# A change to a kernel

A Trainium2 kernel in Tile. Each change is traced through the code before it is run; then its result is given, and at the end why.

## The inputs

From the reference program:

~~~python
D_MODEL = 2048
BATCH = 1
SEQ = 512
DEPTH = 1
DEC_BATCH = 1
DEC_SEQ = 64
PAST_LEN = 128
CHUNK = 64
N_HEADS = 8
HEAD_DIM = 128
D_SB = N_HEADS * HEAD_DIM
POOL_WINDOWS = (2, 4, 8, 16)
N_POOL_GROUPS = len(POOL_WINDOWS)
D_POOL = 1024
POOL_GROUP = D_POOL // N_POOL_GROUPS
POOL_OUT = D_MODEL // N_POOL_GROUPS
POOL_PAST = max(POOL_WINDOWS) - 1
D_IN = 3 * D_SB + D_POOL + 2 * D_MODEL
D_FF = -(-8 * D_MODEL // (3 * 256)) * 256
DN_ALPHA = (2 * DEPTH) ** 0.25
DN_BETA = (8 * DEPTH) ** -0.25
Q_BLOCK = 128
LN_EPS = 1e-5
kernel_name = "stickbreak_pool_hybrid_stream_step"
_first_inputs = setup_inputs
_narrow_inputs = setup_inputs
~~~

The reference program's inputs, by name, type and shape:

~~~text
x_prompt: float32 [1, 512, 2048]
x_sample: float32 [1, 64, 2048]
c_prompt: float32 [1, 2048]
c_sample: float32 [1, 2048]
cache_k: float32 [1, 1, 8, 128, 128]
cache_v: float32 [1, 1, 8, 128, 128]
state_pool: float32 [1, 1, 15, 1024]
w_ada: float32 [1, 2048, 12288]
b_ada: float32 [1, 12288]
w_in: float32 [1, 2048, 8192]
w_sb_out: float32 [1, 1024, 2048]
w_pool: float32 [1, 4, 256, 512]
pool_scale: float32 [1, 2048]
w_out: float32 [1, 2048, 2048]
ln1_g: float32 [1, 2048]
ln1_b: float32 [1, 2048]
w_gate: float32 [1, 2048, 5632]
w_up: float32 [1, 2048, 5632]
w_down: float32 [1, 5632, 2048]
ln2_g: float32 [1, 2048]
ln2_b: float32 [1, 2048]
~~~

## The kernel

This version passes the check below. Parts that the changes do not touch are left out, as marked.

~~~python
from contextlib import ExitStack
import concourse.bass as bass
import concourse.tile as tile
from concourse import bass_isa, mybir
from concourse._compat import with_exitstack
from concourse.masks import make_identity
F32 = mybir.dt.float32
F32R = mybir.dt.float32r
AF = mybir.ActivationFunctionType
OP = mybir.AluOpType
PSUM = bass.MemoryType.PSUM
P = 128
D = 2048
KT = 16
TP = 512
TS = 64
T = TP + TS
HS = (320, 256)
HOFF = (0, 320)
NH = 8
PAST = 128
DFF = 5632
NF = DFF // P
WINS = (2, 4, 8, 16)
ALPHA = 2.0 ** 0.25
EPS = 1e-5
QSCALE = 128.0 ** -0.5
def split3(ap, a):
    return ap.rearrange("p (a b) -> p a b", a=a)
@with_exitstack
def tile_trunk(ctx, tc, x_prompt, x_sample, c_prompt, c_sample, cache_k, cache_v, state_pool,
# ... lines 32 to 35 left out
    sb = ctx.enter_context(tc.tile_pool(name="sb", bufs=1))
    pp = ctx.enter_context(tc.tile_pool(name="pp", bufs=1, space=PSUM))
    dp = ctx.enter_context(tc.tile_pool(name="dp", bufs=1, space=bass.MemoryType.DRAM))
    ctx.enter_context(tc.manual_schedule())
    w_ada_v = w_ada[0].rearrange("(k p) n -> p k n", p=P)
    w_in_v = w_in[0].rearrange("(k p) n -> p k n", p=P)
# ... lines 42 to 46 left out
    XH = [None, None]
    XL = [[None] * 8, [None] * 8]
    def new_xh(hf, dt=F32R):
        XH[hf] = sb.tile([P, KT, HS[hf]], dt, name="xh", tag=f"xh{hf}")
        return XH[hf]
    def new_xl(hf, i, dt=F32R):
        XL[hf][i] = sb.tile([P, 2, HS[hf]], dt, name="xl", tag=f"xl{hf}_{i}")
        return XL[hf][i]
    def xl(hf, j):
        return XL[hf][j // 2][:, j % 2, :]
    RAW = [sb.tile([P, 2048], F32, name=f"raw{i}") for i in range(3)]
    HI = [sb.tile([P, 2048], F32R, name=f"hi{i}") for i in range(2)]
    LO = [sb.tile([P, 2048], F32R, name=f"lo{i}") for i in range(2)]
    def region(tag, shape, dt=F32):
        return sb.tile(shape, dt, name=tag, tag=tag)
    def f(ap):
        return ap.bitcast(F32)
    MM = [pp.tile([P, 1024], F32, name=f"mm{i}") for i in range(2)]
    AT = [pp.tile([P, 512], F32, name=f"at{i}") for i in range(4)]
    AXD = [dp.tile([P, KT, n], F32, name=f"axd{i}") for i, n in enumerate(HS)]
    ADAD = dp.tile([1, 2, 8192], F32, name="adad")
    ident = sb.tile([P, P], F32, name="ident")
    tri = sb.tile([P, P], F32, name="tri")
    ones = sb.tile([P, P], F32, name="ones")
    vt1 = sb.tile([P, P], F32, name="vt1")
    vt2 = sb.tile([P, 48], F32, name="vt2")
    stT = sb.tile([P, 8, 15], F32, name="stT")
    csil = sb.tile([P, 32], F32, name="csil")
    shsc = sb.tile([P, 2, KT, 2], F32, name="shsc")
    mods = sb.tile([P, 2, 64], F32, name="mods")
    small = sb.tile([P, 48], F32, name="small")
    icnt, nhalf, mv = small[:, 0:15], small[:, 15:16], small[:, 16:20]
    st6 = small[:, 20:44].rearrange("p (a b) -> p a b", a=4)
    c4 = sb.tile([P, 192], F32R, name="c4")
    misc = sb.tile([P, 3072], F32, name="misc")
    class Carve:
        def __init__(self, t, at=0):
            self.t, self.o = t, at
        def __call__(self, n):
            self.o += n
            assert self.o <= self.t.shape[1], self.o
            return self.t[:, self.o - n:self.o]
    def split(hi, lo, src, eng=None):
        nc.scalar.activation(hi, src, AF.Copy)
        (eng or nc.vector).tensor_tensor(lo, src, f(hi), op=OP.subtract)
    class Ring:
        def __init__(self, slots):
            self.slots, self.items, self.done, self.nl, self.nu = slots, [], [], 0, 0
        def add(self, ap):
            self.items.append(ap)
            self.done.append(False)
        def view(self, i):
            kk, cols = self.items[i].shape[1], self.items[i].shape[2]
            return split3(self.slots[i % len(self.slots)][:, :kk * cols], kk)
        def load(self):
            n = len(self.slots)
            while self.nl < len(self.items) and (self.nl < n or self.done[self.nl - n]):
                nc.sync.dma_start(self.view(self.nl), self.items[self.nl])
                self.nl += 1
        def release(self, i):
            self.done[i] = True
            self.load()
        def use(self):
            self.nu += 1
            return self.nu - 1
    class Weights(Ring):
        def __init__(self, slots, pairs, engs=(None,)):
            super().__init__(slots)
            self.ready, self.pairs, self.engs = [], pairs, engs
        def advance(self):
            if self.nu < len(self.items):
                i = self.use()
                raw = self.view(i)
                kk, n = raw.shape[1], raw.shape[1] * raw.shape[2]
                hi, lo = (split3(t[:, :n], kk) for t in self.pairs[i % len(self.pairs)])
                split(hi, lo, raw, nc.gpsimd if fill.bg and fill.bg[0][0] == "mod" else self.engs[i % len(self.engs)])
                self.release(i)
                self.ready.append((hi, lo))
        def take(self, ahead=True):
            depth = len(self.pairs) - 1 if ahead else 1
            while len(self.ready) < depth and self.nu < len(self.items):
                self.advance()
            b = self.ready.pop(0)
            if ahead:
                self.advance()
            return b
    PAIRS = [(HI[t][:, o:o + 1024], LO[t][:, o:o + 1024]) for t in range(2) for o in (0, 1024)]
    q = Weights([RAW[t][:, o:o + 1024] for t in range(2) for o in (0, 1024)], PAIRS)
    qa = Ring([RAW[2][:, 0:1024], RAW[2][:, 1024:2048]])
    class Fill:
        def __init__(self):
            self.n = 0
            self.todo = []
            self.slow = []
            self.bg = []
            self.credit = 0.0
            self.last = 0
            self.rate = 0.2
        def at(self, slot, fn):
            self.todo.append((self.n + slot, fn))
            self.todo.sort(key=lambda e: e[0])
        def tick(self):
            while self.todo and self.todo[0][0] <= self.n:
                self.todo.pop(0)[1]()
            for _ in range(2 if len(self.slow) > 17 else 1):
                if self.slow:
                    self.slow.pop(0)()
            self.step()
            self.n += 1
# ... lines 156 to 170 left out
        def flush_bg(self):
            while self.bg:
                self.bg.pop(0)[2]()
        def flush(self):
            while self.todo:
                self.todo.pop(0)[1]()
        def flush_slow(self):
            while self.slow:
                self.slow.pop(0)()
    fill = Fill()
    state = {"ps": 0}
    def next_ps():
        state["ps"] += 1
        return MM[state["ps"] % 2]
    def reg(ps, slot, hf, n=None):
        n = HS[hf] if n is None else n
        return ps[:, 512 - n:512] if slot == 0 else ps[:, 512:512 + n]
    def mm_steps(outs, wh, wl, col, ks, xk, xs, first=True, last=True):
        n = len(ks)
        for i, k in enumerate(ks):
            s, e = first and i == 0, last and i == n - 1
            cw = slice(col, col + P)
            for o, (xh, xl) in zip(outs, xs):
                nc.tensor.matmul(o, wh[:, k, cw], xh(xk + k), start=s, stop=False)
            for o, (xh, xl) in zip(outs, xs):
                nc.tensor.matmul(o, wh[:, k, cw], xl(xk + k), start=False, stop=False)
            for o, (xh, xl) in zip(outs, xs):
                nc.tensor.matmul(o, wl[:, k, cw], xh(xk + k), start=False, stop=e)
            fill.tick()
    def xsel(hf):
        return (lambda k: XH[hf][:, k, :], lambda k: xl(hf, k))
    XS = [xsel(0), xsel(1)]
    def k16(outs, xs):
        for b in range(2):
            mm_steps(outs, *q.take(), 0, range(8), 8 * b, xs, first=b == 0, last=b == 1)
    def full_tile(ps=None):
        ps = next_ps() if ps is None else ps
        ada_block()
        ada_block()
        k16([reg(ps, 0, 0), reg(ps, 1, 1)], XS)
        return ps[:, 192:768]
    def newton_rsqrt(out, var, n, tmp):
        v, y = tmp
        nc.vector.tensor_scalar_add(v, var, EPS)
        nc.scalar.preload_act_table_set("natural_log_exp_and_others")
        nc.scalar.activation(y, v, AF.Ln)
        nc.scalar.activation(out, y, AF.Exp, scale=-0.5)
        nc.vector.tensor_tensor(y, v, out, op=OP.mult)
        nc.vector.tensor_tensor(y, y, out, op=OP.mult)
        nc.vector.tensor_scalar(y, y, -0.5, 1.5, op0=OP.mult, op1=OP.add)
        nc.vector.tensor_tensor(out, out, y, op=OP.mult)
    def small_rstd(n):
        nc.vector.tensor_scalar_add(mv[:n, 2:3], mv[:n, 1:2], EPS)
        nc.gpsimd.tensor_tensor(mv[:n, 3:4], mv[:n, 2:3], nhalf[:n], op=OP.pow)
    late = {}
    for g in range(32):
        for kb in range(4):
            qa.add(w_ada_v[:, kb * 4:kb * 4 + 4, 4096 + 256 * g:4096 + 256 * g + 256])
    def ada_block():
        if qa.nu == len(qa.items):
            return
        i = qa.use()
        grp, kb = divmod(i, 4)
        raw = qa.view(i)
        acc = split3(late["acc"][grp % 2], 2)
        def madd(k, v):
            s = csil[:, v * 16 + kb * 4 + k:v * 16 + kb * 4 + k + 1]
            if kb == 0 and k == 0:
                nc.vector.tensor_scalar(acc[:, v, :], raw[:, k, :], s, None, op0=OP.mult)
            else:
                nc.vector.scalar_tensor_tensor(acc[:, v, :], raw[:, k, :], s, acc[:, v, :],
                                               op0=OP.mult, op1=OP.add)
            if k == 3 and v == 1:
                qa.release(i)
                if kb == 3:
                    nc.gpsimd.partition_all_reduce(late["red"], late["acc"][grp % 2], P, bass_isa.ReduceOp.add)
                    nc.gpsimd.dma_start(ADAD[:, :, 256 * grp:256 * grp + 256], split3(late["red"][0:1, :], 2)[0:1])
        fill.slow += [lambda k=k, v=v: madd(k, v) for k in range(4) for v in range(2)]
    def add16(v, c0):
        for b in range(2):
            q.add(v[:, 8 * b:8 * b + 8, c0:c0 + P])
    for h in range(1, NH):
        for part in range(3):
            add16(w_in_v, part * 1024 + h * P)
    gcols = {("A", j): 4096 + j * P for j in range(16)}
    gcols.update({("B", j): 6144 + j * P for j in range(16)})
    add16(w_in_v, gcols["B", 0])
    add16(w_in_v, gcols["A", 0])
    add16(w_in_v, gcols["B", 1])
    for hf in range(2):
        for j in range(16):
            q.add(w_sb_v[:, :, j * P:j * P + P])
    GATES = {0: [(1, "A")]}
    GATES.update({g: [(4 * g, "B"), (4 * g, "A")] for g in range(1, 4)})
    GDONE = {(0, "B"), (0, "A"), (1, "B")}
    for g in range(4):
        for c in range(2):
            add16(w_in_v, 3072 + (2 * g + c) * P)
        for j, t in GATES[g]:
            add16(w_in_v, gcols[t, j])
            GDONE.add((j, t))
        q.add(w_pool[0, g].rearrange("(k p) n -> p k n", p=P))
        for j in range(4 * g, 4 * g + 4):
            for t in "BA":
                if (j, t) not in GDONE:
                    add16(w_in_v, gcols[t, j])
    for hf in (1, 0):
        for j in range(16):
            add16(w_out_v, j * P)
    for hf in (1, 0):
# ... lines 281 to 285 left out
    for c in range(2, 11):
        for ft in range(4 * c, 4 * c + 4):
            add16(w_gate_v, ft * P)
            add16(w_up_v, ft * P)
        for hf in range(2 if c == 10 else 1):
            for b in range(8):
                q.add(w_down_v[:, 4 * c:4 * c + 4, b * 256:b * 256 + 256])
    xt0 = new_xh(0, F32).rearrange("p a b -> p (a b)")
    xt1 = new_xh(1, F32).rearrange("p a b -> p (a b)")
    xt2 = region("oc", [P, 5120])
    xtok = [xt0[:, 0:2048], xt0[:, 2048:4096], xt1[:, 0:2048], xt1[:, 2048:4096], xt2[:, 0:2048]]
    ntok = [128, 128, 128, 128, 64]
    cv = Carve(misc)
    t1, t2, t3, zz = cv(128), cv(128), cv(1024), cv(128)
    e4 = small[:, 44:46]
    cv.o = 0
    mu_r, rs_r = cv(576), cv(576)
    cv.o = 1408
    arow = cv(512)
    ut = [cv(576), cv(576)]
    wraw = xt2[:, 4096:4864]
    wsp = region("late", [P, 2, 768], F32R)
    nc.scalar.dma_start(t1[0:96, :], b_ada[0].rearrange("(a b) -> a b", b=P))
    nc.scalar.dma_start(t1[96:112, :], c_prompt[0].rearrange("(a b) -> a b", b=P))
    nc.scalar.dma_start(t1[112:128, :], c_sample[0].rearrange("(a b) -> a b", b=P))
    for i in range(4):
        nc.sync.dma_start(xtok[i], x_prompt[0, 128 * i:128 * i + 128, :])
    nc.sync.dma_start(xtok[4][0:64, :], x_sample[0])
    nc.scalar.dma_start(t2[0:16, :], pool_scale[0].rearrange("(a b) -> a b", b=P))
    nc.scalar.dma_start(t2[16:32, :], ln1_g[0].rearrange("(a b) -> a b", b=P))
    nc.scalar.dma_start(t2[32:48, :], ln1_b[0].rearrange("(a b) -> a b", b=P))
    nc.scalar.dma_start(t3[0:15, :], state_pool[0, 0])
    make_identity(nc, ident)
    nc.gpsimd.memset(ones, 1.0)
    nc.gpsimd.memset(nhalf, -0.5)
    nc.gpsimd.affine_select(out=tri, in_=ones, compare_op=OP.is_gt, fill=0.0, base=0,
                            pattern=[[-1, P]], channel_multiplier=1)
    nc.gpsimd.iota(icnt, pattern=[[1, 15]], base=1, channel_multiplier=0, allow_small_or_imprecise_dtypes=True)
    nc.vector.reciprocal(icnt, icnt)
    nc.gpsimd.memset(zz, 0.0)
    halves = [t[:, o:o + 1024] for t in (RAW[0], RAW[1], RAW[2], xt2[:, 2048:4096]) for o in (0, 1024)]
    q0 = Weights(halves, PAIRS,
                 (None, nc.gpsimd, None, nc.gpsimd, None, None, nc.gpsimd, None))
    for i in range(8):
        for part in range(2):
            for kb in range(4):
                c0 = part * 2048 + i * 256
                q0.add(w_ada_v[:, kb * 4:kb * 4 + 4, c0:c0 + 256])
    def load_w(i):
        v = wraw.rearrange("p (c k n) -> p c k n", c=3, k=2)
        for c in range(3):
            nc.sync.dma_start(v[:, c], w_in_v[:, 2 * i:2 * i + 2, 1024 * c:1024 * c + P])
    q0.load()
    nc.tensor.transpose(AT[3][:, 0:128], t1, ident)
    nc.vector.tensor_copy(vt1, AT[3][:, 0:128])
    nc.scalar.activation(csil, vt1[:, 96:128], AF.Silu)
    c4v = c4[:, 0:64].rearrange("p (k f) -> p f k", f=4)
    csv = split3(csil, 2)
    nc.scalar.activation(c4[:, 64:192], zz, AF.Copy)
    split(c4v[:, 0:2, :], c4v[:, 2:4, :], csv)
    nc.vector.tensor_tensor(e4[0:4, :], ident[0:4, 0:2], ident[0:4, 2:4], op=OP.add)
    axt0 = region("oa", [P, KT, 320])
    axt1 = [region(t, [P, 8, 256]) for t in ("ob0", "ob1")]
    def axt(hf, j, n, a, e):
        return axt0[:, j:j + n, a:e] if hf == 0 else axt1[j // 8][:, j % 8:j % 8 + n, a:e]
    bank = {"n": 0}
    def stats(i):
        n = ntok[i]
        xt = xtok[i][0:n]
        for s in range(4):
            nc.vector.bn_stats(st6[0:n, s, :], xt[:, s * 512:s * 512 + 512])
        nc.vector.bn_aggr(mv[0:n, 0:2], st6[0:n])
        small_rstd(n)
    def xpose(i):
        n = ntok[i]
        t0 = 128 * i if i < 4 else TP
        for b in range(4):
            p = AT[bank["n"] % 4]
            bank["n"] += 1
            for jj in range(4):
                j = 4 * b + jj
                nc.tensor.transpose(p[:, jj * n:jj * n + n], xtok[i][0:n, j * P:j * P + P], ident[0:n, 0:n])
            pv = split3(p[:, 0:4 * n], 4)
            for hf in range(2):
                a, e = max(t0, HOFF[hf]), min(t0 + n, HOFF[hf] + HS[hf])
                if a < e:
                    nc.scalar.activation(axt(hf, 4 * b, 4, a - HOFF[hf], e - HOFF[hf]), pv[:, :, a - t0:e - t0],
                                         AF.Copy, scale=ALPHA)
        p = MM[i % 2]
        nc.tensor.matmul(p[:, 0:n], mv[0:n, 0:1].to_broadcast([n, P]), ident[0:n, 0:n], start=True, stop=True)
        nc.tensor.matmul(p[:, 512:512 + n], mv[0:n, 3:4].to_broadcast([n, P]), ident[0:n, 0:n], start=True, stop=True)
        nc.vector.tensor_scalar(mu_r[:, t0:t0 + n], p[:, 0:n], ALPHA, None, op0=OP.mult)
        nc.vector.tensor_scalar(rs_r[:, t0:t0 + n], p[:, 512:512 + n], 1.0 / ALPHA, None, op0=OP.mult)
    for i in range(5):
        stats(i)
        if i == 0:
            nc.tensor.transpose(AT[3][:, 128:176], t2[0:48, :], ident[0:48, 0:48])
            nc.vector.tensor_copy(vt2, AT[3][:, 128:176])
            for c in range(8):
                nc.tensor.transpose(AT[3][:, 256 + 15 * c:271 + 15 * c], t3[0:15, c * P:c * P + P], ident[0:15, 0:15])
            nc.vector.tensor_copy(stT.rearrange("p a b -> p (a b)"), AT[3][:, 256:376])
        xpose(i)
    PS0 = [(reg(t, 0, 0), reg(t, 1, 1)) for t in MM] + [(AT[0][:, 192:512], AT[1][:, 0:256])]
    SEG = [[(0, 320, 0)], [(0, 192, 0), (192, 256, 1)]]
    def ada_minis(i):
        pm = AT[2 + i % 2][:, 0:8]
        for part in range(2):
            for jj in range(2):
                c = part * 4 + jj * 2
                nc.tensor.matmul(pm[:, c:c + 2], arow[0:4, part * 256 + jj * P:part * 256 + jj * P + P],
                                 e4[0:4, :], start=True, stop=True)
        pv = pm.rearrange("p (s j v) -> p s j v", s=2, j=2)
        for part in range(2):
            b = vt1[:, part * 16 + 2 * i:part * 16 + 2 * i + 2][:, :, None].to_broadcast([P, 2, 2])
            nc.vector.scalar_tensor_tensor(shsc[:, part, 2 * i:2 * i + 2, :], pv[:, part], float(part), b,
                                           op0=OP.add, op1=OP.add)
    def center_x(j):
        for hf in range(2):
            o = HOFF[hf]
            nc.gpsimd.tensor_tensor(ut[j % 2][:, o:o + HS[hf]], axt(hf, j, 1, 0, HS[hf])[:, 0, :],
                                    mu_r[:, o:o + HS[hf]], op=OP.subtract)
    def make_u(i):
        pieces = []
        def scale(j):
            t = ut[j % 2]
            for hf in range(2):
                for a, e, v in SEG[hf]:
                    o = HOFF[hf]
                    nc.vector.scalar_tensor_tensor(t[:, o + a:o + e], t[:, o + a:o + e], shsc[:, 1, j, v:v + 1],
                                                   rs_r[:, o + a:o + e], op0=OP.mult, op1=OP.mult)
                    nc.scalar.activation(XH[hf][:, j, a:e], t[:, o + a:o + e], AF.Identity, bias=shsc[:, 0, j, v:v + 1])
        def low(j):
            t = ut[j % 2]
            for hf in range(2):
                for a, e, v in SEG[hf]:
                    o = HOFF[hf]
                    nc.vector.scalar_tensor_tensor(xl(hf, j)[:, a:e], t[:, o + a:o + e], shsc[:, 0, j, v:v + 1],
                                                   f(XH[hf][:, j, a:e]), op0=OP.add, op1=OP.subtract)
        for hf in range(2):
            if i == 0:
                new_xh(hf)
            new_xl(hf, i)
        return [lambda: scale(2 * i), lambda: scale(2 * i + 1), lambda: low(2 * i), lambda: low(2 * i + 1)]
    def split_w(i):
        split(wsp[:, 0], wsp[:, 1], wraw)
    def prog(i, c, k):
        w = [wsp[:, s].rearrange("p (c k n) -> p c k n", c=3, k=2)[:, c] for s in range(2)]
        mm_steps(PS0[c], w[0], w[1], 0, [k], 2 * i, XS,
                 first=i + k == 0, last=i == 7 and k == 1)
    center_x(0)
    center_x(1)
    for i in range(10):
        ps = AT[2 + i % 2]
        u = []
        if 1 <= i <= 8:
            u = make_u(i - 1)
        for b in range(8):
            if i < 8:
                wh, wl = q0.take()
                part, kb = divmod(b, 4)
                for k in range(4):
                    kk = kb * 4 + k
                    o = ps[:, part * 256:part * 256 + 256]
                    nc.tensor.matmul(o, c4[:, 4 * kk:4 * kk + P], wh[:, k, :], start=kk == 0, stop=False)
                    nc.tensor.matmul(o, c4[:, 4 * kk:4 * kk + P], wl[:, k, :], start=False, stop=kk == 15)
            if i == 0 and b == 2:
                load_w(0)
            if 1 <= i <= 8:
                if b == 0:
                    nc.vector.tensor_copy(arow[0:4, :], AT[2 + (i - 1) % 2][0:4, :])
                if b == 1:
                    ada_minis(i - 1)
                if 2 <= b < 6:
                    u[b - 2]()
                if 4 <= b < 6 and i < 8:
                    center_x(2 * i + b - 4)
            if i >= 2 and b >= 2:
                prog(i - 2, (b - 2) // 2, b % 2)
        if i == 7:
            qa.load()
            q.load()
        if 1 <= i <= 8:
            split_w(i - 1)
            if i < 8:
                load_w(i)
    nc.sync.dma_start(AXD[0], axt0)
    for i in range(2):
        nc.sync.dma_start(AXD[1][:, 8 * i:8 * i + 8, :], axt1[i])
    lt = Carve(region("late", [P, 1536]))
    late["acc"], late["red"] = [lt(512), lt(512)], lt(512)
    nc.scalar.preload_act_table_set("natural_log_exp_and_others")
    o0 = region("oa", [P, 2, 8, 320], F32R)
    o1 = [region(t, [P, 8, 256], F32R) for t in ("ob0", "ob1")]
    ohl = [(o0[:, 0], o0[:, 1]), (o1[0], o1[1])]
    oc = Carve(region("oc", [P, 5120]))
    qT, kT, vT, bA, bB = oc(576), oc(640), oc(640), oc(1408), oc(1408)
    cv = Carve(misc)
    v_tok, k_tok, ckT = cv(640), cv(640), cv(128)
    CK = [cv(128), cv(128)]
    CV = [cv(128), cv(128)]
    cv.o = 0
    sigA = [None, cv(576)]
    cv.o = 640
    sigB = [None, cv(576)]
    y3 = cv(576)
    cv.o = 1920
    sigA[0], sigB[0] = cv(576), cv(576)
    nc.gpsimd.memset(kT[:, 576:640], 0.0)
    nc.gpsimd.memset(vT[:, 576:640], 0.0)
    def load_cache(h):
        nc.gpsimd.dma_start(CK[h % 2], cache_k[0, 0, h])
        nc.gpsimd.dma_start(CV[h % 2], cache_v[0, 0, h])
    CB = [(0, 512), (512, 448), (960, 448)]
    BLK = [(0, 0, 0), (1, 512, 128), (2, 960, 256), (2, 1216, 384)]
    POFF = [0, 512, 960, 1216]
    PBANK = [(0, 0), (1, 0), (2, 0), (2, 256)]
    PASTC, NEWC = 896, 1344
    def bankof(c):
        b = 0 if c < 512 else (1 if c < 960 else 2)
        return b, c - (0, 512, 960)[b]
    def psl(c, n):
        b, o = bankof(c)
        return AT[b][:, o:o + n]
    def attention(h):
        def f_tp1():
            p = AT[3]
            nc.tensor.transpose(p[:, 0:128], CK[h % 2], ident)
            nc.tensor.transpose(p[:, 128:256], kT[:, 512:640], ident)
            nc.tensor.transpose(p[:, 256:384], vT[:, 512:640], ident)
            nc.scalar.activation(ckT, p[:, 0:128], AF.Copy)
            nc.scalar.activation(k_tok[:, 512:640], p[:, 128:256], AF.Copy)
            nc.scalar.activation(v_tok[:, 512:640], p[:, 256:384], AF.Copy)
        def f_tpv():
            p = AT[2]
            for b in range(4):
                nc.tensor.transpose(p[:, b * P:b * P + P], vT[:, b * P:b * P + P], ident)
            nc.scalar.activation(v_tok[:, 0:512], p, AF.Copy)
            nc.gpsimd.dma_start(v_prompt[0, 0, h].rearrange("(b p) d -> p b d", p=P), split3(v_tok[:, 0:512], 4))
            nc.gpsimd.dma_start(v_sample[0, 0, h], v_tok[0:64, 512:640])
        def f_tpk():
            p = AT[3]
            for b in range(4):
                nc.tensor.transpose(p[:, b * P:b * P + P], kT[:, b * P:b * P + P], ident)
            nc.scalar.activation(k_tok[:, 0:512], p, AF.Copy)
            nc.gpsimd.dma_start(k_prompt[0, 0, h].rearrange("(b p) d -> p b d", p=P), split3(k_tok[:, 0:512], 4))
            nc.gpsimd.dma_start(k_sample[0, 0, h], k_tok[0:64, 512:640])
        def f_z(b):
            nc.tensor.matmul(psl(POFF[b], TP - b * P), kT[:, b * P:b * P + P], qT[:, b * P:TP], start=True, stop=True)
        def f_zs():
            nc.tensor.matmul(psl(NEWC, 64), kT[:, 512:640], qT[:, TP:T], start=True, stop=True)
            nc.tensor.matmul(psl(PASTC, 64), ckT, qT[:, TP:T], start=True, stop=True)
# ... lines 537 to 550 left out
        def f_s(b):
            n = TP - b * P
            o = psl(POFF[b], n)
            for b2 in range(b, 4):
                nc.tensor.matmul(o[:, (b2 - b) * P:n], tri if b2 == b else ones, bA[:, POFF[b2]:POFF[b2] + TP - b2 * P],
                                 start=b2 == b, stop=b2 == 3)
        def f_ss():
            nc.tensor.matmul(psl(NEWC, 64), tri, bA[:, NEWC:NEWC + 64], start=True, stop=True)
            nc.tensor.matmul(psl(PASTC, 64), tri, bA[:, PASTC:PASTC + 64], start=True, stop=False)
            nc.tensor.matmul(psl(PASTC, 64), ones, bA[:, NEWC:NEWC + 64], start=False, stop=True)
        def f_w():
            for i, (c, n) in enumerate(CB):
                nc.vector.tensor_tensor(bB[:, c:c + n], bB[:, c:c + n], AT[i][:, 0:n], op=OP.subtract)
            nc.scalar.activation(bB, bB, AF.Exp)
        def f_av():
            for b in range(4):
                nc.tensor.matmul(AT[0][:, b * P:TP], v_tok[:, b * P:b * P + P], bB[:, POFF[b]:POFF[b] + TP - b * P],
                                 start=b == 0, stop=b == 3)
            nc.tensor.matmul(AT[1][:, 0:64], CV[h % 2], bB[:, PASTC:PASTC + 64], start=True, stop=False)
            nc.tensor.matmul(AT[1][:, 0:64], v_tok[:, 512:640], bB[:, NEWC:NEWC + 64], start=False, stop=True)
            for hf, a, n, src in ((0, 0, 320, AT[0][:, 0:320]), (1, 0, 192, AT[0][:, 320:512]),
                                  (1, 192, 64, AT[1][:, 0:64])):
                split(ohl[hf][0][:, h, a:a + n], ohl[hf][1][:, h, a:a + n], src)
        fill.at(1, f_tp1)
        fill.at(1, f_tpv)
        fill.at(3, lambda: f_z(0))
        fill.at(4, lambda: f_z(1))
        fill.at(6, f_tpk)
        fill.at(7, lambda: f_z(2))
        fill.at(7, lambda: f_z(3))
        fill.at(8, f_zs)
        fill.at(8, f_el)
        for i, b in enumerate((0, 1, 2, 3)):
            fill.at(30 + i, lambda b=b: f_s(b))
        fill.at(34, f_ss)
        fill.at(34, f_w)
        fill.at(45, f_av)
        if h + 2 < NH:
            fill.at(47, lambda: load_cache(h + 2))
    load_cache(0)
    load_cache(1)
    for h in range(NH):
        for c, (dst, scale) in enumerate(((qT, QSCALE), (kT[:, 0:576], 1.0), (vT[:, 0:576], 1.0))):
            if h or c < 2:
                ps = full_tile() if h else MM[c][:, 192:768]
                nc.scalar.activation(dst, ps, AF.Copy, scale=scale)
            else:
                nc.scalar.activation(dst[:, 0:320], PS0[2][0], AF.Copy)
                nc.scalar.activation(dst[:, 320:576], PS0[2][1], AF.Copy)
        attention(h)
    ps = full_tile()
    nc.scalar.activation(sigB[0], ps, AF.Copy)
    ps = full_tile()
    nc.scalar.activation(sigA[0], ps, AF.Copy)
    ps = full_tile()
    nc.scalar.activation(sigB[1], ps, AF.Copy)
    MV = [None, None]
    osel = [(lambda k, hf=hf: ohl[hf][0][:, k, :], lambda k, hf=hf: ohl[hf][1][:, k, :]) for hf in range(2)]
    for hf in range(2):
        n = HS[hf]
        def ya_evac(ps, j):
            if j == 0:
                MV[hf] = region("oc" if hf == 0 else "oa", [P, KT, n])
            nc.scalar.activation(MV[hf][:, j:j + 2, :].rearrange("p a b -> p (a b)"), ps[:, 512 - n:512 + n], AF.Copy)
        j0 = 0
        if hf == 0:
            blks = [q.take(False) for _ in range(4)]
            pss = [next_ps(), next_ps()]
            for j in range(4):
                mm_steps([reg(pss[j // 2], j % 2, hf)], *blks[j], 0, range(7), 0, [osel[hf]], last=False)
            fill.flush()
            for j in range(4):
                mm_steps([reg(pss[j // 2], j % 2, hf)], *blks[j], 0, range(7, 8), 0, [osel[hf]], first=False)
                if j < 3:
                    q.advance()
                if j % 2:
                    ya_evac(pss[j // 2], j - 1)
            j0 = 4
        for j in range(j0, 16, 2):
            ada_block()
            ps = next_ps()
            for s in range(2):
                mm_steps([reg(ps, s, hf)], *q.take(), 0, range(8), 0, [osel[hf]])
            ya_evac(ps, j)
    dhl = region("ob0", [P, 2, 2, 576], F32R)
    DH, DL = dhl[:, 0], dhl[:, 1]
    ob = Carve(region("ob1", [P, 2104]))
    pb, sw = ob(606), [ob(606), ob(606)]
    tail, pout = ob(30), ob(256)
    dsel = [(lambda k, hf=hf: DH[:, k, HOFF[hf]:HOFF[hf] + HS[hf]],
             lambda k, hf=hf: DL[:, k, HOFF[hf]:HOFF[hf] + HS[hf]]) for hf in range(2)]
    yts = [sw[0][:, 0:576], sw[1][:, 0:576], pb[:, 0:576], y3]
    nc.scalar.activation(sigB[0], sigB[0], AF.Sigmoid)
    nc.scalar.activation(sigA[0], sigA[0], AF.Sigmoid)
    nc.scalar.activation(sigB[1], sigB[1], AF.Sigmoid)
    def pool_channel(g, c, ps):
        win = WINS[g]
        ct = 2 * g + c
        nc.scalar.activation(pb[:, 15:527], ps[:, 0:512], AF.Copy)
        nc.scalar.activation(pb[:, 542:606], ps[:, 512:576], AF.Copy)
        nc.gpsimd.memset(pb[:, 0:15], 0.0)
        nc.vector.tensor_copy(pb[:, 527:542], stT[:, ct, :])
        nc.vector.tensor_copy(tail[:, 0:15], pb[:, 512:527])
        nc.vector.tensor_copy(tail[:, 15:30], pb[:, 591:606])
        s, w, i = pb, 1, 0
        while w < win:
# ... lines 657 to 661 left out
        nc.vector.scalar_tensor_tensor(d[:, 0:512], s[:, 15:527], 1.0 / win, pb[:, 15:527],
                                       op0=OP.mult, op1=OP.subtract)
        nc.vector.scalar_tensor_tensor(d[:, 512:576], s[:, 542:606], 1.0 / win, pb[:, 542:606],
                                       op0=OP.mult, op1=OP.subtract)
        nc.vector.tensor_tensor(s[:, 15:14 + win], s[:, 15:14 + win], icnt[:, 0:win - 1], op=OP.mult)
        nc.vector.tensor_tensor(d[:, 0:win - 1], s[:, 15:14 + win], pb[:, 15:14 + win], op=OP.subtract)
        split(DH[:, c, :], DL[:, c, :], d[:, 0:576])
        def outs():
            nc.tensor.transpose(AT[3][0:30, 0:128], tail, ident)
            po = pout[0:30, (ct % 2) * P:(ct % 2) * P + P]
            nc.vector.tensor_copy(po, AT[3][0:30, 0:128])
            nc.gpsimd.dma_start(pool_prompt[0, 0, :, ct * P:ct * P + P], po[0:15, :])
            nc.gpsimd.dma_start(pool_sample[0, 0, :, ct * P:ct * P + P], po[15:30, :])
        fill.at(6, outs)
    def gate(j, t):
        ps = full_tile()
        nc.scalar.activation((sigA if t == "A" else sigB)[j % 2], ps, AF.Sigmoid)
    mt = misc[:, 1792:1920]
    mb = small[:, 44:46]
    def make_mb():
        nc.vector.tensor_reduce(mb[:, 0:1], vt2[:, 32:48], axis=mybir.AxisListType.X, op=OP.add)
        nc.tensor.matmul(AT[2][:, 0:1], ones, mb[:, 0:1], start=True, stop=True)
        nc.vector.tensor_scalar(vt2[:, 32:48], vt2[:, 32:48], AT[2][:, 0:1], None, op0=OP.subtract)
        nc.vector.tensor_scalar(mb[:, 1:2], AT[2][:, 0:1], ALPHA, None, op0=OP.mult)
    def load_mods():
        nc.gpsimd.dma_start(mt, ADAD.rearrange("o v (t n) -> (o v t) n", n=P))
    def make_mods():
        nc.tensor.transpose(AT[0][:, 0:128], mt, ident)
        bb = vt1[:, 32:96][:, None, :].to_broadcast([P, 2, 64])
        nc.vector.tensor_tensor(mods, split3(AT[0][:, 0:128], 2), bb, op=OP.add)
        nc.vector.tensor_scalar_add(mods[:, :, 32:48], mods[:, :, 32:48], 1.0)
    nc.gpsimd.memset(ones, 1.0 / D)
    fill.at(12, make_mb)
    for g in range(4):
        for c in range(2):
            ps = full_tile()
            pool_channel(g, c, ps)
        for j, t in GATES[g]:
# ... lines 700 to 714 left out
        for jj in range(4):
            j = 4 * g + jj
            y = yts[jj]
            if g == 3 and jj == 2:
                fill.flush_slow()
                load_mods()
            if g == 3 and jj == 3:
                fill.at(8, make_mods)
            if (j, "B") not in GDONE:
                gate(j, "B")
            nc.gpsimd.tensor_tensor(y, y, sigB[j % 2], op=OP.mult)
            if (j, "A") not in GDONE:
                gate(j, "A")
            for hf in range(2):
                m = MV[hf][:, j, :]
                sl = slice(HOFF[hf], HOFF[hf] + HS[hf])
                nc.vector.tensor_tensor(m, m, sigA[j % 2][:, sl], op=OP.mult)
                (nc.vector if j >= 14 else nc.gpsimd).tensor_tensor(m, m, y[:, sl], op=OP.add)
    fill.flush()
    def modv(kind, j, v):
        c = {"g1": 0, "sh2": 16, "sc2": 32, "g2": 48}[kind] + j
        return mods[:, v, c:c + 1]
    cv = Carve(misc)
    axb = [cv(640), cv(640)]
    cv.o = 2048
    SR = [cv(320), cv(256)]
    s1_t = cv(320)
    cv.o = 1280
    nwt = [cv(320), cv(320)]
    lt = Carve(region("late", [P, 1536]))
    s2_t, rs_t, sqt = lt(320), lt(320), [lt(320), lt(320)] + nwt
    def load_ax(hf, j2):
        n = HS[hf]
        nc.gpsimd.dma_start(split3(axb[j2 % 2][:, 0:2 * n], 2), AXD[hf][:, 2 * j2:2 * j2 + 2, :])
    load_ax(1, 0)
    load_ax(1, 1)
    def split_m(hf, k4):
        nc.scalar.activation(XH[hf][:, k4:k4 + 4, :], MV[hf][:, k4:k4 + 4, :], AF.Copy)
        for k2 in (k4, k4 + 2):
            nc.vector.tensor_tensor(XL[hf][k2 // 2], MV[hf][:, k2:k2 + 2, :], f(XH[hf][:, k2:k2 + 2, :]),
                                    op=OP.subtract)
    for k4 in range(0, 16, 4):
        split_m(1, k4)
        fill.bg.append(("v", 1.6, lambda k4=k4: split_m(0, k4)))
    R0 = region("oa", [P, KT, 320])
    R1 = [region(t, [P, 8, 256]) for t in ("ob0", "ob1")]
    def res(hf, j):
        return R0[:, j, :] if hf == 0 else R1[j // 8][:, j % 8, :]
    def ln_chain(hf):
        n = HS[hf]
# ... lines 765 to 768 left out
        def pe(*pairs):
            def go():
                for src, dst in pairs:
                    nc.tensor.matmul(dst, ones, src, start=True, stop=True)
            steps.append(("pe", 0, go))
        def st(cost, f, kind="v"):
            steps.append((kind, cost, f))
        def acc(eng, s, j, t):
            if j == 0:
                eng.tensor_copy(s, t)
            else:
                eng.tensor_tensor(s, s, t, op=OP.add)
        def center(j):
            x, t = res(hf, j), sqt[j % 4][:, 0:n]
            nc.vector.tensor_tensor(x, x, mean, op=OP.subtract)
            nc.scalar.activation(t, x, AF.Square)
            acc(nc.gpsimd, s2, j, t)
        def affine(j):
            x, t = res(hf, j), sqt[j % 4][:, 0:n]
            nc.vector.scalar_tensor_tensor(x, x, vt2[:, 16 + j:17 + j], rs, op0=OP.mult, op1=OP.mult)
            nc.scalar.activation(x, x, AF.Identity, bias=vt2[:, 32 + j:33 + j])
            nc.scalar.activation(t, x, AF.Square)
            acc(nc.gpsimd, s2, j, t)
            if j:
                acc(nc.vector, s1, j - 1, res(hf, j - 1))
            if j == 15:
                acc(nc.vector, s1, j, x)
        def rstd2():
            t = sqt[0][:, 0:n]
            nc.scalar.activation(t, mean, AF.Square)
            nc.vector.tensor_tensor(t, var, t, op=OP.subtract)
            newton_rsqrt(rs, t, n, nw)
# ... lines 801 to 826 left out
    for hf in (1, 0):
# ... lines 828 to 849 left out
    def down_evac(hf, j, o):
        for a, e, v in SEG[hf]:
            x = res(hf, j)[:, a:e]
            nc.vector.scalar_tensor_tensor(x, o[:, a:e], modv("g2", j, v), x, op0=OP.mult, op1=OP.add)
    cv = Carve(misc)
    sgh = [cv(320), cv(320)]
    hth = [cv(320), cv(320)]
    cv = Carve(misc)
    sgf = [cv(576), cv(576)]
    htf = [cv(576), cv(576)]
    for hf in (1, 0):
# ... lines 861 to 881 left out
    def bcast(v):
        return bass.AP(tensor=v.tensor, offset=v.offset, ap=[[0, P], [1, D]])
# ... lines 884 to 905 left out
    ABANK = AT
    MBANK = [MM[i][:, 512 * s:512 * s + 512] for i in range(2) for s in range(2)]
# ... lines 908 to 949 left out
_INS = ['x_prompt', 'x_sample', 'c_prompt', 'c_sample', 'cache_k', 'cache_v', 'state_pool',
        'w_ada', 'b_ada', 'w_in', 'w_sb_out', 'w_pool', 'pool_scale', 'w_out', 'ln1_g', 'ln1_b',
        'w_gate', 'w_up', 'w_down', 'ln2_g', 'ln2_b']
_OUTS = [((1, 512, 2048), 'float32'), ((1, 64, 2048), 'float32'),
         ((1, 1, 8, 512, 128), 'float32'), ((1, 1, 8, 512, 128), 'float32'), ((1, 1, 15, 1024), 'float32'),
         ((1, 1, 8, 64, 128), 'float32'), ((1, 1, 8, 64, 128), 'float32'), ((1, 1, 15, 1024), 'float32')]
def kernel(**inputs):
# ... lines 957 to 963 left out
    for name in _INS:
        a = _np.ascontiguousarray(inputs[name])
        arrays[f"in_{name}_dram"] = a
        args.append(nc.dram_tensor(f"in_{name}_dram", a.shape, _mybir.dt.from_np(a.dtype), kind="ExternalInput").ap())
    for i, (shape, dtype) in enumerate(_OUTS):
        dt = _mybir.dt.from_np(_np.dtype(dtype))
        args.append(nc.dram_tensor(f"out_{i}_dram", shape, dt, kind="ExternalOutput").ap())
# ... lines 971 to 975 left out
~~~

## The check

Each version is built for the chip and then run in the instruction-level simulator with its race detector on. The run must end, and the outputs must be finite and agree with the reference within bounds. A version can fail by a data race, a semaphore race, a deadlock, NaN or inf, wrong values, a read of memory that it has not written, or a refusal by the build. The simulator fills memory that was never written with NaN and refuses most reads of bytes that still belong to an earlier tile. Tile gives a tile its slot at its first write; tiles of one tag take their slots in the order in which the code first writes them, while other ready work may be reordered; a deadlock over slots is found when the kernel is built.

## Change 1, to the kernel above

~~~diff
--- before.py
+++ after.py
@@ -66,19 +66,16 @@
     AXD = [dp.tile([P, KT, n], F32, name=f"axd{i}") for i, n in enumerate(HS)]
     ADAD = dp.tile([1, 2, 8192], F32, name="adad")
     ident = sb.tile([P, P], F32, name="ident")
-    tri = sb.tile([P, P], F32, name="tri")
-    ones = sb.tile([P, P], F32, name="ones")
     vt1 = sb.tile([P, P], F32, name="vt1")
     vt2 = sb.tile([P, 48], F32, name="vt2")
     stT = sb.tile([P, 8, 15], F32, name="stT")
     csil = sb.tile([P, 32], F32, name="csil")
-    shsc = sb.tile([P, 2, KT, 2], F32, name="shsc")
     mods = sb.tile([P, 2, 64], F32, name="mods")
     small = sb.tile([P, 48], F32, name="small")
     icnt, nhalf, mv = small[:, 0:15], small[:, 15:16], small[:, 16:20]
     st6 = small[:, 20:44].rearrange("p (a b) -> p a b", a=4)
-    c4 = sb.tile([P, 192], F32R, name="c4")
-    misc = sb.tile([P, 3072], F32, name="misc")
+    c4 = region("to", [P, 256], F32R)
+    misc = sb.tile([P, 2880], F32, name="misc")
     class Carve:
         def __init__(self, t, at=0):
             self.t, self.o = t, at
@@ -185,17 +182,17 @@
     def reg(ps, slot, hf, n=None):
         n = HS[hf] if n is None else n
         return ps[:, 512 - n:512] if slot == 0 else ps[:, 512:512 + n]
-    def mm_steps(outs, wh, wl, col, ks, xk, xs, first=True, last=True):
+    def mm_steps(outs, wh, wl, col, ks, xk, xs, first=True, last=True, join=(), hold=()):
         n = len(ks)
         for i, k in enumerate(ks):
             s, e = first and i == 0, last and i == n - 1
             cw = slice(col, col + P)
-            for o, (xh, xl) in zip(outs, xs):
-                nc.tensor.matmul(o, wh[:, k, cw], xh(xk + k), start=s, stop=False)
+            for u, (o, (xh, xl)) in enumerate(zip(outs, xs)):
+                nc.tensor.matmul(o, wh[:, k, cw], xh(xk + k), start=s and u not in join, stop=False)
             for o, (xh, xl) in zip(outs, xs):
                 nc.tensor.matmul(o, wh[:, k, cw], xl(xk + k), start=False, stop=False)
-            for o, (xh, xl) in zip(outs, xs):
-                nc.tensor.matmul(o, wl[:, k, cw], xh(xk + k), start=False, stop=e)
+            for u, (o, (xh, xl)) in enumerate(zip(outs, xs)):
+                nc.tensor.matmul(o, wl[:, k, cw], xh(xk + k), start=False, stop=e and u not in hold)
             fill.tick()
     def xsel(hf):
         return (lambda k: XH[hf][:, k, :], lambda k: xl(hf, k))
@@ -254,7 +251,6 @@
             add16(w_in_v, part * 1024 + h * P)
     gcols = {("A", j): 4096 + j * P for j in range(16)}
     gcols.update({("B", j): 6144 + j * P for j in range(16)})
-    add16(w_in_v, gcols["B", 0])
     add16(w_in_v, gcols["A", 0])
     add16(w_in_v, gcols["B", 1])
     for hf in range(2):
@@ -299,12 +295,13 @@
     t1, t2, t3, zz = cv(128), cv(128), cv(1024), cv(128)
     e4 = small[:, 44:46]
     cv.o = 0
-    mu_r, rs_r = cv(576), cv(576)
+    rs_r, arow = cv(576), cv(512)
     cv.o = 1408
-    arow = cv(512)
+    shsc = cv(64).rearrange("p (s k v) -> p s k v", s=2, v=2)
+    cv.o = 1536
     ut = [cv(576), cv(576)]
-    wraw = xt2[:, 4096:4864]
-    wsp = region("late", [P, 2, 768], F32R)
+    wraw = xt2[:, 4096:5120]
+    wsp = region("late", [P, 2, 1024], F32R)
     nc.scalar.dma_start(t1[0:96, :], b_ada[0].rearrange("(a b) -> a b", b=P))
     nc.scalar.dma_start(t1[96:112, :], c_prompt[0].rearrange("(a b) -> a b", b=P))
     nc.scalar.dma_start(t1[112:128, :], c_sample[0].rearrange("(a b) -> a b", b=P))
@@ -316,25 +313,22 @@
     nc.scalar.dma_start(t2[32:48, :], ln1_b[0].rearrange("(a b) -> a b", b=P))
     nc.scalar.dma_start(t3[0:15, :], state_pool[0, 0])
     make_identity(nc, ident)
-    nc.gpsimd.memset(ones, 1.0)
     nc.gpsimd.memset(nhalf, -0.5)
-    nc.gpsimd.affine_select(out=tri, in_=ones, compare_op=OP.is_gt, fill=0.0, base=0,
-                            pattern=[[-1, P]], channel_multiplier=1)
     nc.gpsimd.iota(icnt, pattern=[[1, 15]], base=1, channel_multiplier=0, allow_small_or_imprecise_dtypes=True)
     nc.vector.reciprocal(icnt, icnt)
     nc.gpsimd.memset(zz, 0.0)
     halves = [t[:, o:o + 1024] for t in (RAW[0], RAW[1], RAW[2], xt2[:, 2048:4096]) for o in (0, 1024)]
     q0 = Weights(halves, PAIRS,
-                 (None, nc.gpsimd, None, nc.gpsimd, None, None, nc.gpsimd, None))
+                 (None, nc.gpsimd) * 4)
     for i in range(8):
         for part in range(2):
             for kb in range(4):
                 c0 = part * 2048 + i * 256
                 q0.add(w_ada_v[:, kb * 4:kb * 4 + 4, c0:c0 + 256])
     def load_w(i):
-        v = wraw.rearrange("p (c k n) -> p c k n", c=3, k=2)
-        for c in range(3):
-            nc.sync.dma_start(v[:, c], w_in_v[:, 2 * i:2 * i + 2, 1024 * c:1024 * c + P])
+        v = wraw.rearrange("p (c k n) -> p c k n", c=4, k=2)
+        for c, c0 in enumerate((0, 1024, 2048, gcols["B", 0])):
+            nc.sync.dma_start(v[:, c], w_in_v[:, 2 * i:2 * i + 2, c0:c0 + P])
     q0.load()
     nc.tensor.transpose(AT[3][:, 0:128], t1, ident)
     nc.vector.tensor_copy(vt1, AT[3][:, 0:128])
@@ -356,6 +350,7 @@
             nc.vector.bn_stats(st6[0:n, s, :], xt[:, s * 512:s * 512 + 512])
         nc.vector.bn_aggr(mv[0:n, 0:2], st6[0:n])
         small_rstd(n)
+        nc.vector.tensor_scalar(xt, xt, mv[0:n, 0:1], None, op0=OP.subtract)
     def xpose(i):
         n = ntok[i]
         t0 = 128 * i if i < 4 else TP
@@ -372,9 +367,7 @@
                     nc.scalar.activation(axt(hf, 4 * b, 4, a - HOFF[hf], e - HOFF[hf]), pv[:, :, a - t0:e - t0],
                                          AF.Copy, scale=ALPHA)
         p = MM[i % 2]
-        nc.tensor.matmul(p[:, 0:n], mv[0:n, 0:1].to_broadcast([n, P]), ident[0:n, 0:n], start=True, stop=True)
         nc.tensor.matmul(p[:, 512:512 + n], mv[0:n, 3:4].to_broadcast([n, P]), ident[0:n, 0:n], start=True, stop=True)
-        nc.vector.tensor_scalar(mu_r[:, t0:t0 + n], p[:, 0:n], ALPHA, None, op0=OP.mult)
         nc.vector.tensor_scalar(rs_r[:, t0:t0 + n], p[:, 512:512 + n], 1.0 / ALPHA, None, op0=OP.mult)
     for i in range(5):
         stats(i)
@@ -385,8 +378,13 @@
                 nc.tensor.transpose(AT[3][:, 256 + 15 * c:271 + 15 * c], t3[0:15, c * P:c * P + P], ident[0:15, 0:15])
             nc.vector.tensor_copy(stT.rearrange("p a b -> p (a b)"), AT[3][:, 256:376])
         xpose(i)
-    PS0 = [(reg(t, 0, 0), reg(t, 1, 1)) for t in MM] + [(AT[0][:, 192:512], AT[1][:, 0:256])]
+        if i >= 2:
+            q0.advance()
+    PS0 = [(MM[0][:, 192:512], MM[0][:, 512:768]), (MM[1][:, 192:512], MM[0][:, 768:1024]),
+           (AT[0][:, 0:320], MM[1][:, 512:768]), (AT[1][:, 0:320], MM[1][:, 768:1024])]
     SEG = [[(0, 320, 0)], [(0, 192, 0), (192, 256, 1)]]
+    for t in MM:
+        nc.tensor.matmul(t[:, 512:1024], zz, zz[:, None, :].to_broadcast([P, 4, P]), start=True, stop=False)
     def ada_minis(i):
         pm = AT[2 + i % 2][:, 0:8]
         for part in range(2):
@@ -399,11 +397,6 @@
             b = vt1[:, part * 16 + 2 * i:part * 16 + 2 * i + 2][:, :, None].to_broadcast([P, 2, 2])
             nc.vector.scalar_tensor_tensor(shsc[:, part, 2 * i:2 * i + 2, :], pv[:, part], float(part), b,
                                            op0=OP.add, op1=OP.add)
-    def center_x(j):
-        for hf in range(2):
-            o = HOFF[hf]
-            nc.gpsimd.tensor_tensor(ut[j % 2][:, o:o + HS[hf]], axt(hf, j, 1, 0, HS[hf])[:, 0, :],
-                                    mu_r[:, o:o + HS[hf]], op=OP.subtract)
     def make_u(i):
         pieces = []
         def scale(j):
@@ -411,7 +404,7 @@
             for hf in range(2):
                 for a, e, v in SEG[hf]:
                     o = HOFF[hf]
-                    nc.vector.scalar_tensor_tensor(t[:, o + a:o + e], t[:, o + a:o + e], shsc[:, 1, j, v:v + 1],
+                    nc.vector.scalar_tensor_tensor(t[:, o + a:o + e], axt(hf, j, 1, a, e)[:, 0, :], shsc[:, 1, j, v:v + 1],
                                                    rs_r[:, o + a:o + e], op0=OP.mult, op1=OP.mult)
                     nc.scalar.activation(XH[hf][:, j, a:e], t[:, o + a:o + e], AF.Identity, bias=shsc[:, 0, j, v:v + 1])
         def low(j):
@@ -429,49 +422,61 @@
     def split_w(i):
         split(wsp[:, 0], wsp[:, 1], wraw)
     def prog(i, c, k):
-        w = [wsp[:, s].rearrange("p (c k n) -> p c k n", c=3, k=2)[:, c] for s in range(2)]
+        w = [wsp[:, s].rearrange("p (c k n) -> p c k n", c=4, k=2)[:, c] for s in range(2)]
         mm_steps(PS0[c], w[0], w[1], 0, [k], 2 * i, XS,
-                 first=i + k == 0, last=i == 7 and k == 1)
-    center_x(0)
-    center_x(1)
-    for i in range(10):
+                 first=i + k == 0, last=i == 7 and k == 1,
+                 join=(1,), hold=() if c % 2 else (1,))
+    def arow_copy(i):
+        nc.vector.tensor_copy(arow[0:4, :], AT[2 + i % 2][0:4, :])
+    PROG = [(c, k) for c in range(4) for k in range(2)]
+    for i in range(8):
         ps = AT[2 + i % 2]
-        u = []
-        if 1 <= i <= 8:
-            u = make_u(i - 1)
+        u = make_u(i - 1) if i else []
         for b in range(8):
-            if i < 8:
-                wh, wl = q0.take()
-                part, kb = divmod(b, 4)
-                for k in range(4):
-                    kk = kb * 4 + k
-                    o = ps[:, part * 256:part * 256 + 256]
-                    nc.tensor.matmul(o, c4[:, 4 * kk:4 * kk + P], wh[:, k, :], start=kk == 0, stop=False)
-                    nc.tensor.matmul(o, c4[:, 4 * kk:4 * kk + P], wl[:, k, :], start=False, stop=kk == 15)
+            wh, wl = q0.take()
+            part, kb = divmod(b, 4)
+            for k in range(4):
+                kk = kb * 4 + k
+                o = ps[:, part * 256:part * 256 + 256]
+                nc.tensor.matmul(o, c4[:, 4 * kk:4 * kk + P], wh[:, k, :], start=kk == 0, stop=False)
+                nc.tensor.matmul(o, c4[:, 4 * kk:4 * kk + P], wl[:, k, :], start=False, stop=kk == 15)
             if i == 0 and b == 2:
                 load_w(0)
-            if 1 <= i <= 8:
+            if i:
                 if b == 0:
-                    nc.vector.tensor_copy(arow[0:4, :], AT[2 + (i - 1) % 2][0:4, :])
-                if b == 1:
+                    arow_copy(i - 1)
+                if b == 2:
                     ada_minis(i - 1)
-                if 2 <= b < 6:
-                    u[b - 2]()
-                if 4 <= b < 6 and i < 8:
-                    center_x(2 * i + b - 4)
-            if i >= 2 and b >= 2:
-                prog(i - 2, (b - 2) // 2, b % 2)
-        if i == 7:
-            qa.load()
-            q.load()
-        if 1 <= i <= 8:
+                if 3 <= b < 7:
+                    u[b - 3]()
+            if i >= 2:
+                prog(i - 2, *PROG[b])
+        if i:
             split_w(i - 1)
-            if i < 8:
-                load_w(i)
+            load_w(i)
+    qa.load()
+    q.load()
+    arow_copy(7)
+    for b in range(2):
+        prog(6, *PROG[b])
+    ada_minis(7)
+    u = make_u(7)
+    for b in range(2, 8):
+        prog(6, *PROG[b])
+        if b < 6:
+            u[b - 2]()
+    split_w(7)
+    for c, k in PROG:
+        prog(7, c, k)
     nc.sync.dma_start(AXD[0], axt0)
     for i in range(2):
         nc.sync.dma_start(AXD[1][:, 8 * i:8 * i + 8, :], axt1[i])
-    lt = Carve(region("late", [P, 1536]))
+    to = region("to", [P, 256])
+    tri, ones = to[:, 0:P], to[:, P:2 * P]
+    nc.gpsimd.memset(ones, 1.0)
+    nc.gpsimd.affine_select(out=tri, in_=ones, compare_op=OP.is_gt, fill=0.0, base=0,
+                            pattern=[[-1, P]], channel_multiplier=1)
+    lt = Carve(region("late", [P, 2048]))
     late["acc"], late["red"] = [lt(512), lt(512)], lt(512)
     nc.scalar.preload_act_table_set("natural_log_exp_and_others")
     o0 = region("oa", [P, 2, 8, 320], F32R)
@@ -480,15 +485,13 @@
     oc = Carve(region("oc", [P, 5120]))
     qT, kT, vT, bA, bB = oc(576), oc(640), oc(640), oc(1408), oc(1408)
     cv = Carve(misc)
-    v_tok, k_tok, ckT = cv(640), cv(640), cv(128)
+    k_tok, v_tok, ckT = cv(640), cv(640), cv(128)
+    CV = [cv(128), cv(128)]
     CK = [cv(128), cv(128)]
-    CV = [cv(128), cv(128)]
     cv.o = 0
+    sigB = [None, cv(576)]
     sigA = [None, cv(576)]
-    cv.o = 640
-    sigB = [None, cv(576)]
     y3 = cv(576)
-    cv.o = 1920
     sigA[0], sigB[0] = cv(576), cv(576)
     nc.gpsimd.memset(kT[:, 576:640], 0.0)
     nc.gpsimd.memset(vT[:, 576:640], 0.0)
@@ -591,15 +594,15 @@
     load_cache(1)
     for h in range(NH):
         for c, (dst, scale) in enumerate(((qT, QSCALE), (kT[:, 0:576], 1.0), (vT[:, 0:576], 1.0))):
-            if h or c < 2:
-                ps = full_tile() if h else MM[c][:, 192:768]
-                nc.scalar.activation(dst, ps, AF.Copy, scale=scale)
+            if h:
+                nc.scalar.activation(dst, full_tile(), AF.Copy, scale=scale)
             else:
-                nc.scalar.activation(dst[:, 0:320], PS0[2][0], AF.Copy)
-                nc.scalar.activation(dst[:, 320:576], PS0[2][1], AF.Copy)
+                nc.scalar.activation(dst[:, 0:320], PS0[c][0], AF.Copy, scale=scale)
+                nc.scalar.activation(dst[:, 320:576], PS0[c][1], AF.Copy, scale=scale)
+                if c == 2:
+                    nc.vector.tensor_copy(sigB[0][:, 0:320], PS0[3][0])
+                    nc.vector.tensor_copy(sigB[0][:, 320:576], PS0[3][1])
         attention(h)
-    ps = full_tile()
-    nc.scalar.activation(sigB[0], ps, AF.Copy)
     ps = full_tile()
     nc.scalar.activation(sigA[0], ps, AF.Copy)
     ps = full_tile()
@@ -615,6 +618,8 @@
         j0 = 0
         if hf == 0:
             blks = [q.take(False) for _ in range(4)]
+            ada_block()
+            ada_block()
             pss = [next_ps(), next_ps()]
             for j in range(4):
                 mm_steps([reg(pss[j // 2], j % 2, hf)], *blks[j], 0, range(7), 0, [osel[hf]], last=False)
@@ -634,9 +639,9 @@
             ya_evac(ps, j)
     dhl = region("ob0", [P, 2, 2, 576], F32R)
     DH, DL = dhl[:, 0], dhl[:, 1]
-    ob = Carve(region("ob1", [P, 2104]))
+    ob = Carve(region("ob1", [P, 2048]))
     pb, sw = ob(606), [ob(606), ob(606)]
-    tail, pout = ob(30), ob(256)
+    tail, pout = lt(30), lt(256)
     dsel = [(lambda k, hf=hf: DH[:, k, HOFF[hf]:HOFF[hf] + HS[hf]],
              lambda k, hf=hf: DL[:, k, HOFF[hf]:HOFF[hf] + HS[hf]]) for hf in range(2)]
     yts = [sw[0][:, 0:576], sw[1][:, 0:576], pb[:, 0:576], y3]
@@ -676,7 +681,7 @@
     def gate(j, t):
         ps = full_tile()
         nc.scalar.activation((sigA if t == "A" else sigB)[j % 2], ps, AF.Sigmoid)
-    mt = misc[:, 1792:1920]
+    mt = lt(128)
     mb = small[:, 44:46]
     def make_mb():
         nc.vector.tensor_reduce(mb[:, 0:1], vt2[:, 32:48], axis=mybir.AxisListType.X, op=OP.add)
@@ -736,12 +741,12 @@
         return mods[:, v, c:c + 1]
     cv = Carve(misc)
     axb = [cv(640), cv(640)]
-    cv.o = 2048
+    cv.o = 1920
     SR = [cv(320), cv(256)]
     s1_t = cv(320)
     cv.o = 1280
     nwt = [cv(320), cv(320)]
-    lt = Carve(region("late", [P, 1536]))
+    lt = Carve(region("late", [P, 2048]))
     s2_t, rs_t, sqt = lt(320), lt(320), [lt(320), lt(320)] + nwt
     def load_ax(hf, j2):
         n = HS[hf]
~~~

### Trace

1. Hunks, in diff order.
 - `tri`, `ones`, `shsc` and `c4` stop being own tiles. `c4` becomes tag `to` [P,256] F32R, and `misc` goes from 3072 to 2880 columns.
 - `mm_steps` gains `join` (no start) and `hold` (no stop).
 - `q` loses the blocks of gate B0.
 - Start-up: `rs_r`, `arow`, `shsc`, `ut` move in `misc`; `wraw` is 1024 wide; `wsp` is [P,2,1024] in `late`; `load_w` loads four weight columns.
 - `stats` centres x in place; `mu_r` and `center_x` go.
 - Three early `q0.advance()` calls; `PS0` gets four entries; two zero matmuls prime MM[:,512:1024].
 - The start-up loop is cut to 8 trips plus a written-out tail.
 - `tri`/`ones` become a second `to` tile; `late` grows to 2048.
 - `v_tok`, `k_tok`, `CK`, `CV`, `sigA`, `sigB`, `y3` are relaid.
 - Head 0 is evacuated from `PS0`, with `sigB[0]` from PS0[3].
 - Two `ada_block()` calls move; `ob1` is 2048; `tail`, `pout`, `mt` go into `late`; `SR` moves to 1920.

2. Space, bytes per partition. The changed tiles were 512+512+256+768+12288+6144+8416 = 28896. They are now 1024+11520+8192+8192 = 28928, 32 more. The rest that is visible: xh0, xl0, oa, oc 81920; xh1, xl1 32768; RAW 24576; HI/LO 32768; ob0 9216 (dhl is its largest); ident, vt1, vt2, stT, csil, mods, small 2528. The total is 212704. The Trainium skill's SBUF page leaves about 208 KiB, about 212,800, so about 100 bytes remain. Unseen tiles could eat that, but none is printed.

3. Tag `to`. Is any column of `c4` read unwritten? Columns 0:64 come from the split and 64:192 from `zz`. The last read is `4*15 : 4*15+128` = 60:188, so 192:256 is never read. The second tile is first written by `memset(ones)`, after the last ada matmul in code order. `ones` and `tri` have no printed reader before that. It closes.

4. `misc` at start-up. t1 0:128, t2 128:256, t3 256:1280, zz 1280:1408, shsc 1408:1472, ut 1536:2688. Does `rs_r` (0:576) clobber t2 or t3? xpose(0) writes 0:128 after t1's transpose, and t2 and t3 are transposed in trip 0 before xpose(0). `arow` 576:1088 is first written in i=1. `zz` survives until the priming matmuls, since nothing touches 1280:1408.

5. Centring. `tensor_scalar(xt, xt, mv[0:n,0:1], ...)` runs on VectorE before the transposes, so axt = ALPHA*(x-mean). Then t = axt*shsc*rs_r with rs_r = rstd/ALPHA, which is the same normalised value. But `AXD` now stores the centred residual instead of ALPHA*x: does that give wrong values? Its use is as the residual under the first layer norm, where `center(j)` subtracts `mean` over all features. A per-token constant drops out of both centre and variance. The later residual is the affine output. The lines that form `mean` in ln_chain are left out, yet a mean of the loaded residual is consistent with the `ones` = 1/D matmuls. No printed output takes x directly.

6. Priming. `matmul(t[:,512:1024], zz, ..., start=True, stop=False)` writes one whole bank, 512 fp32, on 128 partitions, from SBUF operands of F32 zeros. The moving operand is [P,4,128], 512 elements against a [P,512] output; the count agrees. Bits are cleared and then set over the bank, and the data is 0. PS0[0][1] (MM0 512:768) and PS0[1][1] (768:1024) then add with no start, thanks to `join=(1,)`. So neither clears the other, matching the Trainium skill's PSUM page on groups sharing a bank. PS0[2][1] and PS0[3][1] do the same in MM1. First halves: MM0 192:512, MM1 192:512, AT0 0:320, AT1 0:320, each alone in its bank, starting at i+k==0.

7. Is a stop missing? c=0 and c=2 hold, c=1 and c=3 stop on other columns of the bank. `last_mm` has no effect on the chip. `f_av` likewise stops only on columns 384:512 of AT0 and then reads 0:512. Closed.

8. q0 depth. Three advances fill `ready` with items 0,1,2. take() pops 0 and advances 3, into pair 3. The next pops 1 and advances 4 into pair 0, after item 0's matmuls were issued. The last trip finds nothing to advance and pops the remainder: 64 takes for 64 items.

9. Loop.
 - i=1: arow_copy(0) at b=0, ada_minis(0) at b=2, u pieces at b=3..6, then split_w(0), load_w(1).
 - i=2: prog(0,...) eight times with wsp of split 0 and XH columns 0,1; split_w(1) follows at the end.
 - i=7: prog(5), u of 6, split_w(6), load_w(7).
 - Tail: arow_copy(7), prog(6)×8, ada_minis(7) before make_u(7)'s pieces at b=2..5, split_w(7) after the last prog(6), then prog(7).
 All eight slices meet all four columns. AT[3] is read by arow_copy(7) before ada_minis(7) overwrites it. `ut` is rewritten only after both `low` calls.

10. Head layout. k_tok 0:640, v_tok 640:1280, ckT 1280:1408, CV 1408:1664, CK 1664:1920; sigB1 0:576, sigA1 576:1152, y3 1152:1728, sigA0 1728:2304, sigB0 2304:2880. For h=7, sigA0 is written after 16 ticks; it overlaps CK, last read by f_tp1 at slot 1. sigB1 is written after 32 ticks; it overlaps k_tok, last used by f_tpk's DMAs at slot 6. f_av at slot 45 reads v_tok and CV[1], which neither write touches. sigB0 stays clear through all heads. With one full_tile less, f_av falls into the range(7) steps, which read only heads 0..6; `fill.flush()` precedes k=7.

11. Evacuation. Could ScalarE on PS0[2][1] and VectorE on PS0[3][1] collide in one MM1 bank? They belong to one tile, and Tile serialises same-bank accesses of two engines. `full_tile` for h=1 follows in dependence order.

12. Counts. `q` drops B0's two blocks and the code drops its full_tile, so the streams agree. ada_blocks up to g=3, jj=2: 23*2 + 2 + 14 = 62, plus (8+25)*2 = 66, giving 128, so `flush_slow` still covers the last reduction before load_mods.

13. `late`: 1536+30+256+128 = 1950 ≤ 2048. `mt = lt(128)` is bound before `lt` is rebound, and make_mods is flushed before the third `late` tile is written. ob1: 3*606 = 1818. Later `misc`: s1_t ends at 2816, sgf/htf at 2304. Carves in left-out lines cannot be checked.

14. Weighing. No fault appears in the printed lines. The riskiest new accesses are the startless accumulations sharing a bank, closed by the zero matmul with start=True over 512:1024, and the centred AXD, closed by the first norm's mean subtraction. Residual doubt lies in the margin of about 100 bytes and the 3-D moving operand. The forecast is a pass.

Verdict before the run: it passes the check (chance of passing: 77 in 100).

### Result

The version passed the check.

## Why change 1 passed

A near version produced NaN or inf:

~~~text
NonfiniteError: adad_80 has 512 nan elements, 3.125%
~~~

From that version to this one:

~~~diff
--- before.py
+++ after.py
@@ -71,5 +71,4 @@
     stT = sb.tile([P, 8, 15], F32, name="stT")
     csil = sb.tile([P, 32], F32, name="csil")
-    shsc = sb.tile([P, 2, KT, 2], F32, name="shsc")
     mods = sb.tile([P, 2, 64], F32, name="mods")
     small = sb.tile([P, 48], F32, name="small")
@@ -77,5 +76,5 @@
     st6 = small[:, 20:44].rearrange("p (a b) -> p a b", a=4)
     c4 = region("to", [P, 256], F32R)
-    misc = sb.tile([P, 2816], F32, name="misc")
+    misc = sb.tile([P, 2880], F32, name="misc")
     class Carve:
         def __init__(self, t, at=0):
@@ -298,4 +297,6 @@
     cv.o = 0
     rs_r, arow = cv(576), cv(512)
+    cv.o = 1408
+    shsc = cv(64).rearrange("p (s k v) -> p s k v", s=2, v=2)
     cv.o = 1536
     ut = [cv(576), cv(576)]
@@ -350,5 +351,5 @@
         nc.vector.bn_aggr(mv[0:n, 0:2], st6[0:n])
         small_rstd(n)
-        nc.gpsimd.tensor_scalar(xt, xt, mv[0:n, 0:1], None, op0=OP.subtract)
+        nc.vector.tensor_scalar(xt, xt, mv[0:n, 0:1], None, op0=OP.subtract)
     def xpose(i):
         n = ntok[i]
@@ -449,9 +450,9 @@
                 if 3 <= b < 7:
                     u[b - 3]()
-                if b == 7:
-                    split_w(i - 1)
-                    load_w(i)
             if i >= 2:
                 prog(i - 2, *PROG[b])
+        if i:
+            split_w(i - 1)
+            load_w(i)
     qa.load()
     q.load()
@@ -485,13 +486,11 @@
     qT, kT, vT, bA, bB = oc(576), oc(640), oc(640), oc(1408), oc(1408)
     cv = Carve(misc)
-    v_tok, k_tok, ckT = cv(640), cv(640), cv(128)
+    k_tok, v_tok, ckT = cv(640), cv(640), cv(128)
     CV = [cv(128), cv(128)]
     CK = [cv(128), cv(128)]
     cv.o = 0
+    sigB = [None, cv(576)]
     sigA = [None, cv(576)]
-    cv.o = 640
-    sigB = [None, cv(576)]
     y3 = cv(576)
-    cv.o = 1664
     sigA[0], sigB[0] = cv(576), cv(576)
     nc.gpsimd.memset(kT[:, 576:640], 0.0)
@@ -620,4 +619,6 @@
         if hf == 0:
             blks = [q.take(False) for _ in range(4)]
+            ada_block()
+            ada_block()
             pss = [next_ps(), next_ps()]
             for j in range(4):
~~~

The easiest break is a count. Removing gate B0's `full_tile()` also removes two `ada_block()` calls. `qa` holds 32 × 4 = 128 blocks, and a group reaches `ADAD` only at `if kb == 3`. Before `load_mods()`:
- 21 + 2 full tiles give 46.
- The two calls after `blks = [q.take(False) for _ in range(4)]` give 2.
- The `for j in range(j0, 16, 2)` loops give 6 + 8 = 14.
- Eight pool tiles and 25 gates give 66, the gates in the left-out lines being read from `GATES`.

The sum is 128, with none spare; the kernel before the change had 48 + 14 + 66 = 128.

The near version lacks the two calls and has 126. Blocks 126 and 127 are unused, so group 31 is never stored before the load. `fill.flush_slow()` runs only queued work and cannot supply it. That leaves 2 × 256 = 512 of 16384 elements, exactly the message's 3.125%. The code and the checker's NaN fill decide this.

The near version also ran `split_w(i - 1)` before the last `prog(i - 2, ...)`, and its `sigA[0]` at 1664 overlapped `y3` (1216:1792). Both could give wrong values; not run separately. The passing version has neither.

On a chip. No chip run of this version is shown, and a pass in the simulator leaves that open.

The trace in hindsight. Step 12 decided it: its "giving 128" recounts exactly and matches the near version's loss of one group, though the closing step ranked other accesses as riskier. Step 9's order and step 10's layout also hold on recount. Step 2's 212704 bytes recount, with about 100 spare. One sentence of step 8 is false, without effect on the verdict: the last trip, i=7, still advances items 59 to 63 in its first five takes, and only its last three takes find nothing to advance. The 64 takes for 64 items stand. Step 5 rested on the left-out formation of `mean`, step 12 on gates in left-out lines, step 13 on unseen carves. The result settles, for the checker, the doubts over the margin of about 100 bytes, the 3-D moving operand and the centred `AXD`.

To carry over. When a tile computation that also drives background work is removed, recount the background steps up to the point where their result is loaded. A flush of queued work does not supply steps that were never queued.
